# A change to a kernel

A Trainium2 kernel in Tile. Each change is traced through the code before it is run; then its result is given, and at the end why.

## The inputs

From the reference program:

~~~python
D_MODEL = 2048
BATCH = 1
SEQ = 256
DEPTH = 2
N_EVEN = (DEPTH + 1) // 2
N_ODD = DEPTH // 2
BRANCH = D_MODEL
MIX_WIDTH = 2 * BRANCH
A_HEAD_DIM = 128
A_HEADS = BRANCH // A_HEAD_DIM
A_CHUNK = 32
B_GROUPS = 8
B_GROUP_DIM = BRANCH // B_GROUPS
C_CONV = 3
D_HEAD_DIM = 64
D_HEADS = BRANCH // D_HEAD_DIM
D_GROUPS = 4
D_HPG = D_HEADS // D_GROUPS
D_STATE = 128
D_CONV = 3
D_CHUNK = 64
D_XBC = BRANCH + 2 * D_GROUPS * D_STATE
EPS = 1e-6
EV_SIZES = (BRANCH, BRANCH, BRANCH, BRANCH, BRANCH, BRANCH, BRANCH)
OD_SIZES = (BRANCH, BRANCH, BRANCH, BRANCH, BRANCH, D_XBC, 2 * D_HEADS)
EV_COLS = sum(EV_SIZES)
OD_COLS = sum(OD_SIZES)
kernel_name = "hybrid_hgrn2_fnet_shortconv_ssd_encoder"
_drawn_inputs = setup_inputs
def setup_inputs(seed: int = 0) -> dict:
    key = jax.random.key(seed)
    ks = jax.random.split(key, 18)
    f32 = jnp.float32
    nrm = lambda k, shape, s: jax.random.normal(k, shape, f32) * s
    dt_init = jnp.exp(jax.random.uniform(ks[14], (N_ODD, 2, D_HEADS), f32)
                      * (np.log(0.1) - np.log(0.001)) + np.log(0.001))
    return {
        "x": nrm(ks[0], (BATCH, SEQ, D_MODEL), 1.0),
        "norm_w": 1.0 + nrm(ks[1], (DEPTH, D_MODEL), 0.02),
        "final_norm_w": 1.0 + nrm(ks[2], (D_MODEL,), 0.02),
        "ev_w_in": nrm(ks[3], (N_EVEN, D_MODEL, EV_COLS), D_MODEL ** -0.5),
        "ev_w_out": nrm(ks[4], (N_EVEN, MIX_WIDTH, D_MODEL), MIX_WIDTH ** -0.5),
        "hgrn_lb_logits": nrm(ks[5], (DEPTH + 1, BRANCH), 0.1),
        "hgrn_norm_w": 1.0 + nrm(ks[6], (N_EVEN, BRANCH), 0.02),
        "fnet_w": nrm(ks[7], (N_EVEN, B_GROUPS, B_GROUP_DIM, B_GROUP_DIM), B_GROUP_DIM ** -0.5),
        "fnet_b": nrm(ks[8], (N_EVEN, BRANCH), 0.01),
        "od_w_in": nrm(ks[9], (N_ODD, D_MODEL, OD_COLS), D_MODEL ** -0.5),
        "od_w_out": nrm(ks[10], (N_ODD, MIX_WIDTH, D_MODEL), MIX_WIDTH ** -0.5),
        "sconv_w": nrm(ks[11], (N_ODD, C_CONV, BRANCH), C_CONV ** -0.5),
        "ssd_conv_w": nrm(ks[12], (N_ODD, D_CONV, D_XBC), D_CONV ** -0.5),
        "ssd_conv_b": nrm(ks[13], (N_ODD, D_XBC), 0.01),
        "ssd_dt_bias": dt_init + jnp.log(-jnp.expm1(-dt_init)),
        "ssd_a_log": jnp.log(jax.random.uniform(ks[15], (N_ODD, 2, D_HEADS), f32, 1.0, 16.0)),
        "ssd_d": 1.0 + nrm(ks[16], (N_ODD, D_HEADS), 0.1),
        "ssd_norm_w": 1.0 + nrm(ks[17], (N_ODD, BRANCH), 0.02),
    }
def setup_inputs(seed=0):
    import zlib
    import numpy as np
    out = dict(_drawn_inputs(seed))
    spreads = {}
    factors = {'final_norm_w': 7.647,
     'hgrn_norm_w': 5.823,
     'fnet_b': 25.534,
     'ssd_conv_b': 7.334,
     'ssd_norm_w': 19.548}
    for name, (base, spread) in spreads.items():
        noise = np.random.default_rng([zlib.crc32(name.encode()), seed]).standard_normal(out[name].shape)
        drawn = base * np.exp(spread * noise) if base else spread * noise
        out[name] = __import__('jax').numpy.asarray(drawn.astype(out[name].dtype))
    for name, factor in factors.items():
        out[name] = (out[name] * factor).astype(out[name].dtype)
    return out
~~~

## The kernel

This version passes the check below.

~~~python
from contextlib import ExitStack
import numpy as np
import concourse.bass as bass
from concourse import mybir
from concourse._compat import with_exitstack
F32 = mybir.dt.float32
F32R = mybir.dt.float32r
U32 = mybir.dt.uint32
AF = mybir.ActivationFunctionType
ALU = mybir.AluOpType
ADD, SUB, MUL, MIN, MAX = ALU.add, ALU.subtract, ALU.mult, ALU.min, ALU.max
P = 128
D = 2048
L = 256
KT = D // P
EPS = 1e-6
NC, NS = P + 1, P - 1
BIG = 2.0 ** 62
TINY = 2.0 ** -62
PCOL = {}
_n = 0
for _k, _w in (("nw0", 16), ("nw1", 16), ("fnw", 16), ("lb0", 16), ("lb1", 16), ("lb2", 16),
               ("hnw", 16), ("fb", 16), ("sc0", 16), ("sc1", 16), ("sc2", 16), ("cw0", 24),
               ("cw1", 24), ("cw2", 24), ("cb", 24), ("dsk", 16), ("snw", 16), ("f0", 16), ("f128", 16),
               ("dtb", 1), ("alog", 1)):
    PCOL[_k] = _n
    _n += _w
NPAR = -(-_n // 32) * 32
CCOL = {}
_n = 0
for _k, _w in (("ident", 128), ("o2048", 128)):
    CCOL[_k] = _n
    _n += _w
NCON = _n
ACOL = {}
_n = 0
for _k, _w in (("rf", 256), ("rb", 256), ("mf", 128), ("mb", 128), ("ml", 128),
               ("tc", 256), ("cl", 2 * NC), ("sl", 2 * NS)):
    ACOL[_k] = _n
    _n += _w
NACON = _n
def sub(t, off, dims):
    return bass.AP(t.tensor, t.offset + off, [t.ap[0]] + [tuple(d) for d in dims])
@with_exitstack
def encoder_kernel(ctx: ExitStack, tc, xT, xN, w_ev, w_evo, w_od, w_odo, fw, fnr, par, con, acon, tric, outN):
    nc = tc.nc
    V, S, PE = nc.vector, nc.scalar, nc.tensor
    cpool = ctx.enter_context(tc.tile_pool(name="cpool", bufs=1))
    wpool = ctx.enter_context(tc.tile_pool(name="wpool", bufs=1))
    tp = ctx.enter_context(tc.tile_pool(name="tp", bufs=1))
    sp = ctx.enter_context(tc.tile_pool(name="sp", bufs=1))
    ps = ctx.enter_context(tc.tile_pool(name="ps", bufs=1, space=bass.MemoryType.PSUM))
    dpool = ctx.enter_context(tc.tile_pool(name="dpool", bufs=1, space=bass.MemoryType.DRAM))
    S.preload_act_table_set("natural_log_exp_and_others")
    parT = cpool.tile([P, NPAR], F32, tag="par", name="parT")
    conT = cpool.tile([P, NCON], F32, tag="con", name="conT")
    xx = cpool.tile([P, KT, 2, L], F32R, tag="xx", name="xx")
    mm = cpool.tile([P, 2 * KT, 2, L], F32R, tag="mm", name="mm")
    epsT = sp.tile([P, 1], F32, tag="eps", name="epsT")
    x1d = dpool.tile([2, P, D], F32, tag="x1d", name="x1d")
    rd = dpool.tile([64, L], F32, tag="rd", name="rd")
    def pcol(name, i):
        return parT[:, PCOL[name] + i:PCOL[name] + i + 1]
    def ccon(name):
        return conT[:, CCOL[name]:CCOL[name] + 128]
    lpool, N2, NPM = [], 8, 4
    def t1(name, n=L):
        return tp.tile([P, n], F32, tag="t1", name=name, bufs=18)
    def t2(name, shape=(2, L)):
        return lpool[0].tile([P, *shape], F32, tag="t2", name=name, bufs=N2)
    def psum(tag, name, bufs, shape=(512,)):
        return ps.tile([P, *shape], F32, tag=tag, name=name, bufs=bufs)
    def pmain(name):
        return psum("pm", name, NPM)
    def paux(name, shape=(512,)):
        return psum("px", name, 8 - NPM, shape)
    halves = [(src, i, h) for src, n in ((w_ev, 112), (w_evo, 32), (w_od, 105), (w_odo, 32))
              for i in range(n) for h in range(2)]
    n = 2 * (112 + 32)
    halves[n + 1], halves[n + 2] = halves[n + 2], halves[n + 1]
    loaded, ready, waiting = {}, {}, []
    state = {"load": 0, "next": 0, "use": 0}
    HK = KT // 2
    NRAW, NHL, AHEAD = 5, 3, 4
    endp = []
    def load():
        n = state["load"]
        state["load"] = n + 1
        src, i, h = halves[n]
        raw = wpool.tile([P, HK * P], F32, tag=f"raw{n % NRAW}", name=f"raw{n}")
        nc.sync.dma_start(out=raw, in_=src[i][:, h * HK * P:(h + 1) * HK * P])
        loaded[n] = raw
    def fetch():
        n = state["next"]
        state["next"] = n + 1
        if n >= state["load"]:
            load()
        raw = loaded.pop(n)
        kept = n - (len(halves) - 8)
        i = n % NHL if kept < 0 else kept % (2 * NHL)
        pool = wpool if i < NHL else endp[0]
        hi = pool.tile([P, HK * P], F32R, tag=f"hi{i}", name=f"hi{n}")
        lo = pool.tile([P, HK * P], F32R, tag=f"lo{i}", name=f"lo{n}")
        S.activation(hi, raw, AF.Copy)
        V.tensor_tensor(lo, raw, hi.bitcast(F32), SUB)
        ready[n] = (hi, lo)
    def later(n, fn):
        waiting.append((state["use"] + n, len(waiting), fn))
    def due(upto):
        while True:
            now = [w for w in waiting if w is not None and w[0] <= upto]
            if not now:
                return
            w = min(now)
            waiting[w[1]] = None
            w[2]()
    def flush():
        due(1 << 30)
    def half():
        n = state["use"]
        due(n)
        while state["next"] <= min(n + AHEAD, len(halves) - 1):
            fetch()
        state["use"] = n + 1
        return ready.pop(n)
    def gemm_half(out, a, k0, first, last):
        hi, lo = half()
        for k in range(HK):
            PE.matmul(out, lhsT=hi[:, k * P:(k + 1) * P], rhs=a[:, k0 + k].rearrange("p s n -> p (s n)"),
                      start=(first and k == 0), stop=False)
        for k in range(HK):
            PE.matmul(out[:, :L], lhsT=lo[:, k * P:(k + 1) * P], rhs=a[:, k0 + k, 0], start=False,
                      stop=(last and k == HK - 1))
    def gemm(out, a):
        for h in range(2):
            gemm_half(out, a, h * HK, h == 0, h == 1)
    def tproduct(outs, a, k0, n, lag=0):
        def one(b, u, w2, parts):
            for part in parts:
                for k in range(2):
                    for s_ in range(2 - part):
                        PE.matmul(outs[b], lhsT=a[:, k0 + 2 * u + k, s_, b * P:(b + 1) * P],
                                  rhs=w2[part][:, k * 4 * P:(k + 1) * 4 * P],
                                  start=(u == 0 and part == 0 and k == 0 and s_ == 0),
                                  stop=(u == n - 1 and part == 1 and k == 1))
        kept = []
        for u in range(n + lag):
            if u < n:
                kept.append(half())
            if lag:
                for b, v in ((0, u), (1, u - lag)):
                    if 0 <= v < n:
                        one(b, v, kept[v], (0, 1))
            else:
                for part in range(2):
                    for b in range(2):
                        one(b, u, kept[u], (part,))
    def proj(name):
        p = pmain(name)
        gemm(p, xx)
        return p
    def total(name, p):
        u = t1(f"{name}_u")
        S.activation(u, p[:, L:], AF.Copy)
        V.tensor_tensor(u, p[:, :L], u, ADD)
        return u
    def scaled(out, name, p, by):
        n = out.shape[0]
        V.tensor_tensor(out, total(name, p)[:n], by[:n], MUL)
    def split_by(dst, src, w=None):
        if w is None:
            S.activation(dst[:, 0], src, AF.Copy)
            V.tensor_tensor(dst[:, 1], src, dst[:, 0].bitcast(F32), SUB)
        else:
            S.activation(dst[:, 0], src, AF.Copy, scale=w)
            V.scalar_tensor_tensor(dst[:, 1], src, w, dst[:, 0].bitcast(F32), MUL, SUB)
    def rsqrt(name, ms, n):
        pool = tp if n > 8 else sp
        r = pool.tile([P, n], F32, tag=f"rs{n}", name=f"{name}_r", bufs=2)
        t = pool.tile([P, n], F32, tag=f"rs{n}", name=f"{name}_t", bufs=2)
        S.activation(t, ms, AF.Ln, bias=epsT)
        S.activation(r, t, AF.Exp, scale=-0.5)
        V.tensor_tensor(t, r, r, MUL)
        V.scalar_tensor_tensor(t, ms, EPS, t, ADD, MUL)
        V.tensor_scalar(t, t, -0.5, 1.5, MUL, ADD)
        o = pool.tile([P, n], F32, tag=f"{name}_rs", name=f"{name}_rs")
        V.tensor_tensor(o, r, t, MUL)
        return o
    def row_rstd(name, sq):
        p = paux(f"{name}_ms")
        PE.matmul(p[:, :L], lhsT=ccon("o2048"), rhs=sq, start=True, stop=True)
        return rsqrt(name, p[:, :L], L)
    def silu(name, z):
        e = t1(f"{name}_e")
        S.activation(e, z, AF.Exp, scale=-1.0)
        V.tensor_scalar(e, e, BIG, None, MIN)
        S.activation(e, e, AF.Ln, bias=1.0)
        S.activation(e, e, AF.Exp, scale=-1.0)
        V.tensor_tensor(e, e, z, MUL)
        return e
    lay = ExitStack()
    ap_ = lay.enter_context(tc.tile_pool(name="ap", bufs=1))
    lpool.append(ap_)
    nc.sync.dma_start(out=parT, in_=par)
    V.memset(epsT, EPS)
    xcs = []
    for c in range(8):
        if c % 2 == 0:
            load()
        xc = t2(f"x{c}")
        nc.sync.dma_start(out=xc, in_=xT[:, 2 * c:2 * c + 2, :])
        xcs.append(xc)
    for c in range(8):
        if c % 2 == 0:
            fetch()
        for k in range(2):
            split_by(xx[:, 2 * c + k], xcs[c][:, k, :], pcol("nw0", 2 * c + k))
    rs = {}
    def norm0():
        for c in range(8):
            S.activation(xcs[c], xcs[c], AF.Square)
        for n in (4, 2, 1):
            for c in range(n):
                V.tensor_tensor(xcs[c], xcs[c], xcs[c + n], ADD)
        rs["sq"] = t1("sq_x")
        V.tensor_tensor(rs["sq"], xcs[0][:, 0, :], xcs[0][:, 1, :], ADD)
    def norm0b():
        sqs = rs["sq"]
        rs[0] = row_rstd("n0", sqs)
        pt = paux("n0_tok")
        for b in range(2):
            PE.matmul(pt[:, b:b + 1], lhsT=sqs[:, b * P:(b + 1) * P], rhs=ccon("o2048")[:, 0:1],
                      start=True, stop=True)
        rs["tok"] = rsqrt("n0t", pt[:, 0:2], 2)
    later(5, norm0)
    later(8, norm0b)
    with lay:
        acT = ap_.tile([P, NACON], F32, tag="acon", name="acT")
        later(3, lambda: nc.sync.dma_start(out=conT, in_=con))
        later(8, lambda: nc.sync.dma_start(out=acT, in_=acon))
        def ac(name, n):
            return acT[:, ACOL[name]:ACOL[name] + n]
        lbT = sp.tile([P, 16], F32, tag="lb", name="lbT")
        omT = sp.tile([P, 16], F32, tag="om", name="omT")
        g3 = [parT[:, PCOL[f"lb{i}"]:PCOL[f"lb{i}"] + 16] for i in range(3)]
        lbm = sp.tile([P, 16], F32, tag="lbm", name="lbm")
        lbe = sp.tile([P, 3, 16], F32, tag="lbe", name="lbe")
        V.tensor_tensor(lbm, g3[0], g3[1], MAX)
        V.tensor_tensor(lbm, lbm, g3[2], MAX)
        for i in range(3):
            V.tensor_tensor(lbe[:, i, :], g3[i], lbm, SUB)
        S.activation(lbe, lbe, AF.Exp)
        V.tensor_tensor(lbm, lbe[:, 1, :], lbe[:, 2, :], ADD)
        V.tensor_tensor(omT, lbe[:, 0, :], lbm, ADD)
        V.reciprocal(omT, omT)
        V.tensor_tensor(lbT, lbe[:, 0, :], omT, MUL)
        V.tensor_scalar(omT, lbT, -1.0, 1.0, MUL, ADD)
        T1 = [ap_.tile([P, 2, P], F32, tag=f"T1{i}", name=f"T1_{i}") for i in range(2)]
        T2 = [ap_.tile([P, 2, P], F32, tag=f"T2{i}", name=f"T2_{i}") for i in range(2)]
        for t in T1 + T2:
            nc.gpsimd.memset(t, 0.0)
        def hgrn(h, q, Z, v, vo):
            E = t2(f"E{h}")
            S.activation(E, Z, AF.Exp, scale=-1.0)
            V.tensor_scalar(E, E, BIG, None, MIN)
            SG = t2(f"S{h}")
            S.activation(SG, E, AF.Ln, bias=1.0)
            S.activation(SG, SG, AF.Exp, scale=-1.0)
            V.tensor_tensor(E, E, SG, MUL)
            G = t2(f"G{h}")
            S.activation(G, SG, AF.Ln, bias=lbT[:, h:h + 1], scale=omT[:, h:h + 1])
            B = t2(f"B{h}")
            V.tensor_tensor_scan(B[:, 0, :], ac("rf", L), G[:, 0, :], 0.0, MUL, ADD)
            V.tensor_tensor_scan(B[:, 1, ::-1], ac("rb", L)[:, ::-1], G[:, 1, ::-1], 0.0, MUL, ADD)
            DD = t2(f"D{h}")
            V.tensor_tensor(DD.rearrange("p d (c t) -> p d c t", t=64),
                            B.rearrange("p d (c t) -> p d c t", t=64),
                            sub(B, 31, [(257, 2), (64, 4), (0, 64)]), SUB)
            sm = sp.tile([P, 8], F32, tag="sm8", name=f"sm{h}", bufs=2)
            V.tensor_tensor(sm.rearrange("p (d c) -> p d c", d=2), sub(B, 63, [(193, 2), (64, 4)]),
                            sub(B, 31, [(257, 2), (64, 4)]), SUB)
            ar = sp.tile([P, 16], F32, tag="ar", name=f"ar{h}", bufs=2)
            V.tensor_copy(sub(ar, 0, [(2, 2), (1, 2)]), sub(B, 288, [(128, 2), (-193, 2)]))
            V.tensor_copy(sub(ar, 4, [(2, 2), (1, 2)]), sub(sm, 0, [(2, 2), (5, 2)]))
            V.tensor_copy(sub(ar, 9, [(1, 2)]), sub(B, 352, [(-193, 2)]))
            V.tensor_tensor(sub(ar, 8, [(3, 2)]), sub(B, 288, [(-65, 2)]), sub(B, 320, [(-129, 2)]), ADD)
            V.tensor_copy(sub(ar, 13, [(1, 2)]), sub(sm, 1, [(5, 2)]))
            V.tensor_tensor(sub(ar, 12, [(3, 2)]), sub(sm, 0, [(7, 2)]), sub(B, 127, [(257, 2)]), ADD)
            S.activation(ar, ar, AF.Exp)
            DQ = t2(f"DQ{h}")
            S.activation(DQ, DD, AF.Exp)
            S.activation(DD, DD, AF.Exp, scale=-1.0)
            V.tensor_tensor(DQ, DQ, q.unsqueeze(1).to_broadcast([P, 2, L]), MUL)
            V.scalar_tensor_tensor(DD, E, omT[:, h:h + 1], DD, MUL, MUL)
            Q64, K64 = t1(f"q64_{h}"), t1(f"k64_{h}")
            Q28, K28 = t1(f"q28_{h}"), t1(f"k28_{h}")
            for o, src, off, s1, s2, col in ((Q64, DQ, 256, 128, -192, 0), (K64, DD, 0, 128, 320, 4),
                                             (Q28, DQ, 256, -128, 64, 8), (K28, DD, 0, 384, 64, 12)):
                V.tensor_tensor(o.rearrange("p (a b t) -> p a b t", a=2, b=2),
                                sub(src, off, [(s1, 2), (s2, 2), (1, 64)]),
                                sub(ar, col, [(2, 2), (1, 2), (0, 64)]), MUL)
            r = {}
            def scores():
                pa = paux(f"sa{h}", (4, P))
                pb = paux(f"sb{h}", (4, P))
                for b in range(2):
                    c = slice(b * P, (b + 1) * P)
                    PE.matmul(pa[:, b, :], lhsT=DD[:, 0, c], rhs=DQ[:, 0, c], start=True, stop=True)
                    PE.matmul(pa[:, 2 + b, :], lhsT=DD[:, 1, c], rhs=DQ[:, 1, c], start=True, stop=True)
                for b in range(2):
                    c = slice(b * P, (b + 1) * P)
                    n = slice((1 - b) * P, (2 - b) * P)
                    PE.matmul(pb[:, b, :], lhsT=K64[:, c], rhs=Q64[:, c], start=True, stop=True)
                    PE.matmul(pb[:, 3 - b, :], lhsT=K28[:, c], rhs=Q28[:, n], start=True, stop=True)
                a, bb = T1[h % 2], T2[h % 2]
                msk = lambda n: ac(n, P).bitcast(U32).unsqueeze(1).to_broadcast([P, 2, P])
                V.copy_predicated(a, msk("mf"), pa[:, 0:2, :])
                V.copy_predicated(bb, msk("mb"), pa[:, 2:4, :])
                V.copy_predicated(a, msk("ml"), pb[:, 0:2, :])
                ST = t2(f"ST{h}", (4, P))
                S.activation(ST[:, 1:3, :], pb[:, 2:4, :], AF.Copy)
                V.tensor_tensor(ST[:, 0:4:3, :], a, bb, ADD)
                r["ST"] = ST
            def values():
                po = paux(f"po{h}", (2, P))
                for i in range(2):
                    for j in range(2):
                        PE.matmul(po[:, i, :], lhsT=r["ST"][:, 2 * i + j, :], rhs=v[:, j, vo:vo + P],
                                  start=(j == 0), stop=(j == 1))
                ss = sp.tile([P, 2], F32, tag="ss", name=f"ss{h}", bufs=2)
                on = t1(f"on{h}")
                for i in range(2):
                    S.activation(on[:, i * P:(i + 1) * P], po[:, i, :], AF.Square, accum_out=ss[:, i:i + 1])
                S.activation(ss, ss, AF.Ln, bias=epsT, scale=1.0 / P)
                S.activation(ss, ss, AF.Exp, scale=-0.5)
                for i in range(2):
                    S.activation(on[:, i * P:(i + 1) * P], po[:, i, :], AF.Copy, scale=ss[:, i:i + 1])
                r["on"] = on
            def norm():
                pt = paux(f"pt{h}", (2, P))
                for i in range(2):
                    PE.transpose(pt[:, i, :], r["on"][:, i * P:(i + 1) * P], ccon("ident"))
                r["o"] = pt.rearrange("p i n -> p (i n)")
            later(6, scores)
            later(10, values)
            later(12, norm)
            return r
        def evac(name, p):
            z = t1(name)
            scaled(z, name, p, rs[0])
            return z
        def fourier(g, pu):
            fwT = ap_.tile([P, 2, L], F32, tag="fw", name=f"fw{g}", bufs=2)
            nc.sync.dma_start(out=fwT, in_=fw[g])
            fd = sp.tile([P, 2], F32, tag="fd", name=f"fd{g}", bufs=2)
            V.tensor_tensor(fd, parT[:, PCOL["f128"] + 2 * g:PCOL["f128"] + 2 * g + 2],
                            parT[:, PCOL["f0"] + 2 * g:PCOL["f0"] + 2 * g + 2], SUB)
            fwf = t2(f"fwf{g}")
            V.tensor_tensor(fwf[:, 0, :], fwT[:, 0, :], fwT[:, 1, :], ADD)
            V.tensor_tensor(fwf[:, 1, :], fwT[:, 1, :], fwT[:, 0, :], SUB)
            U = t2(f"U{g}")
            for k in range(2):
                scaled(U[:, k, :], f"U{g}_{k}", pu[k], rs[0])
            F = t2(f"F{g}")
            V.tensor_tensor(F[:, 0, :], U[:, 0, :], U[:, 1, :], ADD)
            V.tensor_tensor(F[:, 1, :], U[:, 0, :], U[:, 1, :], SUB)
            tcv = ac("tc", 256)
            clv, slv = ac("cl", 2 * NC).rearrange("p (b n) -> p b n", b=2), ac("sl", 2 * NS).rearrange("p (b n) -> p b n", b=2)
            r = {}
            def channels():
                pp = paux(f"fp{g}", (2, 2, P))
                for lp in range(2):
                    for cp in range(2):
                        PE.matmul(pp[:, lp, cp, :], lhsT=F[:, cp, lp * P:(lp + 1) * P],
                                  rhs=tcv[:, cp * P:(cp + 1) * P], start=True, stop=True)
                Pt = t2(f"fP{g}", (2, 2, 2, 64))
                for lp in range(2):
                    S.activation(Pt[:, lp].rearrange("p h c n -> p c h n"),
                                 pp[:, lp].rearrange("p c (h n) -> p c h n", h=2), AF.Copy)
                r["P"] = Pt
            def positions():
                pm = paux(f"fm{g}")
                for o, n, h, tab, one in ((0, NC, 0, clv, False), (NC, NS, 1, slv, False), (L, NC, 1, clv, True)):
                    for lb in range(2):
                        w = r["P"][:, lb].rearrange("p h c n -> p h (c n)")[:, h, :]
                        if one:
                            w = w[:, 0:1].to_broadcast([P, P])
                        PE.matmul(pm[:, o:o + n], lhsT=w, rhs=tab[:, lb, :], start=(lb == 0), stop=(lb == 1))
                M = t1(f"fM{g}")
                S.activation(M, pm[:, :L], AF.Copy)
                V.memset(M[0:1, NC:L], 0.0)
                y = t2(f"fY{g}")
                for db in range(2):
                    S.activation(y[:, db, 0:NC], pm[:, L:L + NC], AF.Identity, bias=pcol("fb", 2 * g + db),
                                 scale=fd[:, db:db + 1])
                r["M"], r["y"] = M, y
            def mapped():
                M = r["M"]
                py = paux(f"fy{g}", (2, L))
                for db in range(2):
                    d = slice(db * P, (db + 1) * P)
                    PE.matmul(py[:, db, :NC], lhsT=fwf[:, 0, d], rhs=M[:, :NC], start=True, stop=True)
                    PE.matmul(py[:, db, NC:], lhsT=fwf[:, 1, d], rhs=M[:, NC:L], start=True, stop=True)
                y = r["y"]
                V.tensor_tensor(y[:, :, 0:NC], y[:, :, 0:NC], py[:, :, :NC], ADD)
                for db in range(2):
                    r[db] = y[:, db, :]
                V.tensor_tensor(y[:, :, L - 1:P:-1], y[:, :, 1:P], py[:, :, NC:], SUB)
                V.tensor_tensor(y[:, :, 1:P], y[:, :, 1:P], py[:, :, NC:], ADD)
            later(2, channels)
            later(4, positions)
            later(5, mapped)
            return r
        for hp in range(8):
            if hp % 2 == 0:
                pv = [pmain(f"pv{hp}_{b}") for b in range(2)]
                for u in range(8):
                    hi, lo = half()
                    for k in range(2):
                        for b in range(2):
                            for n, (s_, w) in enumerate(((0, hi), (0, lo), (1, hi))):
                                PE.matmul(pv[b], lhsT=xx[:, 2 * u + k, s_, b * P:(b + 1) * P],
                                          rhs=w[:, k * 4 * P:(k + 1) * 4 * P], start=(u == 0 and k == 0 and n == 0),
                                          stop=(u == 7 and k == 1 and n == 2))
                due(state["use"])
                v = ap_.tile([P, 2, 4 * P], F32, tag="v", name=f"v{hp}", bufs=2)
                for b in range(2):
                    V.tensor_scalar(v[:, b, :], pv[b], rs["tok"][:, b:b + 1], None, MUL)
            heads = []
            for i in range(2):
                h = 2 * hp + i
                q = evac(f"q{h}", proj(f"pq{h}"))
                Z = t2(f"Z{h}")
                for d in range(2):
                    scaled(Z[:, d, :], f"Z{h}_{d}", proj(f"pz{h}_{d}"), rs[0])
                heads.append(hgrn(h, q, Z, v, (h % 4) * P))
            four = fourier(hp, [proj(f"pu{hp}_{k}") for k in range(2)])
            def gate_a(h, s, o):
                V.scalar_tensor_tensor(s, s, pcol("hnw", h), o["o"], MUL, MUL)
                split_by(mm[:, h], s)
            def gate_b(n, s, y, k):
                V.tensor_tensor(s, s, y[k], MUL)
                split_by(mm[:, n], s)
            for i in range(2):
                h = 2 * hp + i
                z = evac(f"gz{h}", proj(f"pg{h}"))
                later(2 * i + 2, lambda h=h, s=silu(f"gs{h}", z), o=heads[i]: gate_a(h, s, o))
            for k in range(2):
                z = evac(f"bz{hp}_{k}", proj(f"pbg{hp}_{k}"))
                later(0, lambda n=16 + 2 * hp + k, s=silu(f"bs{hp}_{k}", z), k=k, y=four: gate_b(n, s, y, k))
    flush()
    ss1 = sp.tile([P, 2, 4], F32, tag="ss1", name="ss1")
    ones = cpool.tile([P, P], F32, tag="ones", name="ones")
    nc.gpsimd.memset(ones, 1.0)
    op = ctx.enter_context(tc.tile_pool(name="op", bufs=1))
    def tok(name, bufs=4):
        return op.tile([P, 4 * P], F32, tag="tok", name=name, bufs=bufs)
    def x1_channels(g, x1):
        for j in range(4):
            m = 4 * g + j
            pt = paux(f"x1t{m}", (2, P))
            for b in range(2):
                PE.transpose(pt[:, b, :], x1[b][:, j * P:(j + 1) * P], ccon("ident"))
            split_by(xx[:, m], pt.rearrange("p b n -> p (b n)"), pcol("nw1", m))
    for g in range(4):
        x1 = []
        for b in range(2):
            xr = tok(f"xr{g}_{b}")
            nc.sync.dma_start(out=xr, in_=xN[b, :, g * 4 * P:(g + 1) * 4 * P])
            x1.append(xr)
        po = [pmain(f"o0_{g}_{b}") for b in range(2)]
        tproduct(po, mm, 0, 16)
        for b in range(2):
            V.tensor_tensor(x1[b], x1[b], po[b], ADD)
            nc.sync.dma_start(out=x1d[b, :, g * 4 * P:(g + 1) * 4 * P], in_=x1[b])
            s = tok(f"x1s{g}_{b}", 4)
            S.activation(s, x1[b], AF.Square, accum_out=ss1[:, b, g:g + 1])
        later(2, lambda g=g, x1=x1: x1_channels(g, x1))
    with ExitStack() as lay:
        bp = lay.enter_context(tc.tile_pool(name="bp", bufs=1))
        rs1q = bp.tile([P, L], F32, tag="rs1q", name="rs1q")
        tri = bp.tile([P, 2, P], F32, tag="tri", name="tri")
        nc.sync.dma_start(out=tri, in_=tric)
        def norm1():
            ms = sp.tile([P, 2], F32, tag="ms1", name="ms1")
            V.tensor_reduce(ms, ss1, mybir.AxisListType.X, ADD)
            V.tensor_scalar(ms, ms, 1.0 / D, None, MUL)
            r = rsqrt("n1", ms, 2)
            dia = t1("dia")
            for b in range(2):
                V.tensor_scalar(dia[:, b * P:(b + 1) * P], ccon("ident"), r[:, b:b + 1], None, MUL)
            rs["dia"] = dia
        def norm1b():
            p = paux("n1_bc")
            PE.matmul(p[:, :L], lhsT=ones, rhs=rs["dia"], start=True, stop=True)
            rs[1] = bp.tile([P, L], F32, tag="rs1", name="rs1")
            S.activation(rs[1], p[:, :L], AF.Copy)
            V.tensor_tensor(rs1q, rs[1], rs[1], MUL)
        later(1, norm1)
        later(3, norm1b)
        NPADS = 3
        pads = [sp.tile([P, L + 2], F32, tag=f"pad{i}", name=f"pad{i}") for i in range(NPADS)]
        for t in pads:
            nc.gpsimd.memset(sub(t, 0, [(L + 1, 2)]), 0.0)
        npad = [0]
        def pad():
            npad[0] += 1
            return pads[npad[0] % NPADS]
        def conv(name, pd, w, j, bias=None):
            y = t1(name)
            if bias is None:
                S.activation(y, pd[:, 1:L + 1], AF.Copy, scale=pcol(w + "1", j))
            else:
                S.activation(y, pd[:, 1:L + 1], AF.Identity, scale=pcol(w + "1", j), bias=bias)
            V.scalar_tensor_tensor(y, pd[:, 0:L], pcol(w + "0", j), y, MUL, ADD)
            V.scalar_tensor_tensor(y, pd[:, 2:L + 2], pcol(w + "2", j), y, MUL, ADD)
            return y
        def xbc(name, j, p=None):
            pd = pad()
            scaled(pd[:, 1:L + 1], f"p{name}", proj(f"p{name}") if p is None else p, rs[1])
            y = conv(name, pd, "cw", j, bias=pcol("cb", j))
            s = silu(f"{name}s", y)
            return s
        H2 = 64
        dtp, first_b = pmain("pdt"), pmain("pB0")
        for h in range(2):
            for out in (dtp, first_b):
                gemm_half(out, xx, h * HK, h == 0, h == 1)
        xd, ee, rr, r2, dt, la, sc, rw = [t1(f"dt_{n}")[:H2] for n in ("x", "e", "r", "r2", "dt", "la", "sc", "rw")]
        aneg = sp.tile([H2, 1], F32, tag="aneg", name="aneg")
        on = bp.tile([H2, P], F32, tag="on", name="on")
        nc.gpsimd.memset(on, 1.0)
        nc.gpsimd.memset(rw, 0.0)
        def steps_a():
            V.tensor_scalar(xd, xd, parT[:H2, PCOL["dtb"]:PCOL["dtb"] + 1], None, ADD)
            V.tensor_scalar(ee, xd, -1.0, None, MUL)
            V.tensor_tensor(ee, ee, xd, MIN)
            S.activation(ee, ee, AF.Exp)
            S.activation(aneg, parT[:H2, PCOL["alog"]:PCOL["alog"] + 1], AF.Exp)
            V.tensor_scalar(rr, ee, 2.0, None, ADD)
            V.reciprocal(rr, rr)
            V.tensor_tensor(rr, rr, ee, MUL)
            V.tensor_tensor(r2, rr, rr, MUL)
            V.tensor_scalar(ee, r2, 2.0 / 17, 2.0 / 15, MUL, ADD)
        def steps_b(ns):
            for n in ns:
                V.tensor_tensor(ee, ee, r2, MUL)
                V.tensor_scalar(ee, ee, 2.0 / n, None, ADD)
        def steps_c():
            V.tensor_tensor(ee, ee, rr, MUL)
            V.scalar_tensor_tensor(dt, xd, 0.0, ee, MAX, ADD)
            V.tensor_scalar(la, dt, aneg, -1.0, MUL, MUL)
            V.tensor_tensor_scan(sc[:, P:L], on, la[:, P:L], 0.0, MUL, ADD)
            V.tensor_tensor_scan(sc[:, P - 1::-1], on, la[:, P - 1::-1], 0.0, MUL, ADD)
            V.tensor_copy(rw[:32, P:L], sc[:32, P:L])
            V.tensor_scalar(rw[:32, 0:P - 1], sc[:32, 1:P], -1.0, None, MUL)
            V.tensor_scalar(rw[32:H2, P + 1:L], sc[32:H2, P:L - 1], -1.0, None, MUL)
            V.tensor_copy(rw[32:H2, 0:P], sc[32:H2, 0:P])
            nc.sync.dma_start(out=rd, in_=rw)
        scaled(xd, "dt", dtp, rs[1])
        DT = 14
        later(DT - 8, steps_a)
        for i, ns in enumerate(((13,), (11, 9), (7, 5), (3, 1))):
            later(DT - 6 + i, lambda ns=ns: steps_b(ns))
        later(DT, steps_c)
        ldt = bp.tile([P, 2, H2], F32, tag="ldt", name="ldt")
        bj = bp.tile([P, 2, H2], F32, tag="bj", name="bj")
        def steps():
            pr = paux("dt_t", (2, 2, H2))
            for b in range(2):
                c = slice(b * P, (b + 1) * P)
                PE.transpose(pr[:, 0, b, :], rw[:, c], ccon("ident")[:H2, :H2])
                PE.transpose(pr[:, 1, b, :], dt[:, c], ccon("ident")[:H2, :H2])
            V.tensor_scalar(ldt, pr[:, 1, :, :], TINY, None, MAX)
            S.activation(ldt, ldt, AF.Ln)
            V.tensor_tensor(bj, ldt, pr[:, 0, :, :], SUB)
        later(DT + 4, steps)
        sqd = bp.tile([P, L], F32, tag="sqd", name="sqd")
        def ssd_pair(t, cb, xs):
            r = {}
            def weights():
                px = paux(f"xt{t}", (2, P))
                for b in range(2):
                    PE.transpose(px[:, b, :], xs[:, b * P:(b + 1) * P], ccon("ident"))
                xj = t1(f"xj{t}")
                S.activation(xj, px.rearrange("p b n -> p (b n)"), AF.Copy)
                r["x"] = xj
                for i in range(2):
                    h = 2 * t + i
                    ab = bp.tile([P, 2, L], F32, tag="ab", name=f"ab{h}", bufs=4)
                    for d in range(2):
                        nc.sync.dma_start(out=ab[:, d, :], in_=rd[32 * d + h:32 * d + h + 1, :].partition_broadcast(P))
                    e = bp.tile([P, 768], F32, tag="e3", name=f"e{h}", bufs=4)
                    for o, n, src, b, d in ((0, 256, ab[:, 0, :], 0, 0), (256, 256, ab[:, 1, :], 1, 1),
                                            (512, 128, ab[:, 1, 0:P], 0, 1), (640, 128, ab[:, 0, P:L], 1, 0)):
                        c = 32 * d + h
                        V.tensor_scalar(e[:, o:o + n], src, bj[:, b, c:c + 1], ldt[:, b, c:c + 1], ADD, MIN)
                    S.activation(e, e, AF.Exp)
                    V.tensor_tensor(e, e, cb, MUL)
                    dg = sub(e, 0, [(384, 2), (1, P)])
                    V.tensor_tensor(dg, dg, e[:, 512:768].rearrange("p (b n) -> p b n", b=2), ADD)
                    r[i] = e
            def outputs():
                py = paux(f"py{t}")
                for i in range(2):
                    for b in range(2):
                        PE.matmul(py[64 * i:64 * i + 64, :L], lhsT=r["x"][:, b * P + 64 * i:b * P + 64 * i + 64],
                                  rhs=r[i][:, b * L:(b + 1) * L], start=(b == 0), stop=(b == 1))
                V.scalar_tensor_tensor(xs, xs, pcol("dsk", t), py[:, :L], MUL, ADD)
                V.tensor_tensor(xs, xs, r["z"], MUL)
                s = t1(f"ysq{t}")
                S.activation(s, xs, AF.Square)
                if t == 0:
                    V.tensor_copy(sqd, s)
                else:
                    V.tensor_tensor(sqd, sqd, s, ADD)
                split_by(mm[:, KT + t], xs, pcol("snw", t))
            later(6, weights)
            later(11, outputs)
            return r
        def gconv(t):
            ci = t1(f"ci{t}")
            scaled(ci, f"pci{t}", proj(f"pci{t}"), rs1q)
            pd = pad()
            scaled(pd[:, 1:L + 1], f"pcc{t}", proj(f"pcc{t}"), ci)
            y = conv(f"cv{t}", pd, "sc", t)
            b_ = t1(f"cb_{t}")
            scaled(b_, f"pcb{t}", proj(f"pcb{t}"), rs[1])
            V.tensor_tensor(y, y, b_, MUL)
            z = t1(f"cz{t}")
            scaled(z, f"pcg{t}", proj(f"pcg{t}"), rs[1])
            s = silu(f"cs{t}", z)
            V.tensor_tensor(s, s, y, MUL)
            split_by(mm[:, t], s)
        for g in range(4):
            Bt = xbc(f"B{g}", 16 + g, first_b if g == 0 else None)
            Ct = xbc(f"C{g}", 20 + g)
            cb = bp.tile([P, 768], F32, tag="cb", name=f"cb{g}", bufs=2)
            def products(g=g, Bt=Bt, Ct=Ct, cb=cb):
                pc = [paux(f"cb{g}_{b}") for b in range(2)]
                for b in range(2):
                    PE.matmul(pc[b][:, :L], lhsT=Bt[:, b * P:(b + 1) * P], rhs=Ct, start=True, stop=True)
                for o, b, c, m in ((0, 0, 0, 0), (128, 0, P, None), (256, 1, 0, None), (384, 1, P, 1),
                                   (512, 0, 0, 1), (640, 1, P, 0)):
                    if m is None:
                        S.activation(cb[:, o:o + P], pc[b][:, c:c + P], AF.Copy)
                    else:
                        V.tensor_tensor(cb[:, o:o + P], pc[b][:, c:c + P], tri[:, m, :], MUL)
            later(4, products)
            for t in range(4 * g, 4 * g + 4):
                if t == 0:
                    gconv(t)
                xs = xbc(f"x{t}", t)
                pair = ssd_pair(t, cb, xs)
                z = t1(f"z{t}")
                scaled(z, f"pz{t}", proj(f"pz{t}"), rs[1])
                pair["z"] = silu(f"zs{t}", z)
                if t > 0:
                    gconv(t)
        flush()
        pt = paux("nd_tok")
        for b in range(2):
            PE.matmul(pt[:, b:b + 1], lhsT=sqd[:, b * P:(b + 1) * P], rhs=ccon("o2048")[:, 0:1], start=True, stop=True)
        rsd = rsqrt("nd", pt[:, 0:2], 2)
    fin = ctx.enter_context(tc.tile_pool(name="fin", bufs=1))
    xf = cpool.tile([P, KT, 2, L], F32, tag="xx", name="xf").rearrange("p a b c -> p (a b c)")
    x2, fnT = xf[:, :2 * D].rearrange("p (b n) -> p b n", b=2), xf[:, 2 * D:3 * D]
    nc.sync.dma_start(out=fnT, in_=fnr.partition_broadcast(P))
    endp.append(fin)
    ss2 = sp.tile([P, 2, 4], F32, tag="ss2", name="ss2")
    cols = lambda g: slice(g * 4 * P, (g + 1) * 4 * P)
    def close(g, b):
        v = x2[:, b, cols(g)]
        V.tensor_tensor(v, v, pC[b], ADD)
        s = tok(f"x2s{g}_{b}")
        S.activation(s, v, AF.Square, accum_out=ss2[:, b, g:g + 1])
        if g < 3:
            V.tensor_tensor(v, v, fnT[:, cols(g)], MUL)
            return
        ms = sp.tile([P, 1], F32, tag="ms2", name=f"ms2_{b}", bufs=2)
        V.tensor_reduce(ms, ss2[:, b, :], mybir.AxisListType.X, ADD)
        V.tensor_scalar(ms, ms, 1.0 / D, None, MUL)
        r = rsqrt(f"n2_{b}", ms, 1)
        V.scalar_tensor_tensor(v, v, r, fnT[:, cols(3)], MUL, MUL)
        nc.sync.dma_start(out=outN[b, :, cols(3)], in_=v)
        for e in range(3):
            w = x2[:, b, cols(e)]
            if e == 1:
                V.tensor_scalar(w, w, r, None, MUL)
            else:
                S.activation(w, w, AF.Copy, scale=r)
            nc.sync.dma_start(out=outN[b, :, cols(e)], in_=w)
    for g in range(4):
        pD = [pmain(f"oD{g}_{b}") for b in range(2)]
        pC = [pmain(f"oC{g}_{b}") for b in range(2)]
        for b in range(2):
            nc.sync.dma_start(out=x2[:, b, cols(g)], in_=x1d[b, :, cols(g)])
        tproduct(pD, mm, KT, 8)
        for b in range(2):
            v = x2[:, b, cols(g)]
            V.scalar_tensor_tensor(v, pD[b], rsd[:, b:b + 1], v, MUL, ADD)
        tproduct(pC, mm, 0, 8, lag=3 if g == 3 else 0)
        for b in range(2):
            close(g, b)
def cols_tile(w):
    K, N = w.shape
    return np.ascontiguousarray(w.reshape(K // P, P, N // P, P).transpose(2, 1, 0, 3)).reshape(N // P, P, K)
def constants():
    con = np.zeros((P, NCON), np.float32)
    i = np.arange(P)
    con[:, CCOL["ident"]:CCOL["ident"] + P] = np.eye(P)
    con[:, CCOL["o2048"]:CCOL["o2048"] + P] = 1.0 / D
    tri = np.ascontiguousarray(np.stack([i[:, None] <= i[None, :], i[:, None] >= i[None, :]], axis=1)
                               .astype(np.float32))
    ac = np.zeros((P, NACON), np.float32)
    t = np.arange(L)
    ac[:, ACOL["rf"]:ACOL["rf"] + L] = t % 64 != 0
    ac[:, ACOL["rb"]:ACOL["rb"] + L] = t % 64 != 63
    same = (i[:, None] // 64) == (i[None, :] // 64)
    ac[:, ACOL["mf"]:ACOL["mf"] + P] = same & (i[:, None] <= i[None, :])
    ac[:, ACOL["mb"]:ACOL["mb"] + P] = same & (i[:, None] >= i[None, :])
    ac[:, ACOL["ml"]:ACOL["ml"] + P] = ~same
    m = np.arange(P)
    ang = lambda f: 2 * np.pi * ((m[:, None] * np.asarray(f)[None, :]) % L) / L
    ev, od = np.arange(0, P, 2), np.arange(1, P, 2)
    ce, se, alt = np.cos(ang(ev)), np.sin(ang(ev)), (-1.0) ** m
    ce[:, 0], se[:, 0] = (1 + alt) / 2, (alt - 1) / 2
    put = lambda n, v: ac.__setitem__((slice(None), slice(ACOL[n], ACOL[n] + v.shape[1])), v / 16)
    put("tc", np.concatenate([ce, se, np.cos(ang(od)), np.sin(ang(od))], axis=1))
    pos = lambda lb, f: 2 * np.pi * (((m + lb * P)[:, None] * f[None, :]) % L) / L
    put("cl", np.concatenate([np.cos(pos(lb, np.arange(0, NC))) for lb in range(2)], axis=1))
    put("sl", np.concatenate([np.sin(pos(lb, np.arange(1, P))) for lb in range(2)], axis=1))
    return con, ac, tri
def kernel(**inputs):
    import concourse.bacc as _bacc
    import concourse.tile as _tile
    from concourse.bass_utils import run_bass_kernel_spmd as _run
    a = {k: np.asarray(v) for k, v in inputs.items()}
    col = lambda v: np.ascontiguousarray(v.reshape(-1, P).T)
    padc = lambda v: np.concatenate([v.reshape(-1), np.zeros(P - v.size, v.dtype)]).reshape(P, 1)
    xT = np.ascontiguousarray(a["x"][0].T.reshape(KT, P, L).transpose(1, 0, 2))
    sc, cw, lb = a["sconv_w"][0], a["ssd_conv_w"][0], a["hgrn_lb_logits"]
    par = np.concatenate(
        [col(a["norm_w"][0]), col(a["norm_w"][1]), col(a["final_norm_w"]), col(lb[0]), col(lb[1]), col(lb[2]),
         col(a["hgrn_norm_w"][0]), col(a["fnet_b"][0]), col(sc[0]), col(sc[1]), col(sc[2]), col(cw[0]),
         col(cw[1]), col(cw[2]), col(a["ssd_conv_b"][0]), col(np.repeat(a["ssd_d"][0], 64)),
         col(a["ssd_norm_w"][0]), col(a["fnet_w"][0][:, 0]), col(a["fnet_w"][0][:, P]), padc(a["ssd_dt_bias"]), padc(a["ssd_a_log"])], axis=1)
    par = np.pad(par, ((0, 0), (0, NPAR - par.shape[1])))
    w = a["ev_w_in"][0]
    B = cols_tile(w)
    q, i_, ff, fb, g, u, bg = (B[16 * n:16 * n + 16] for n in range(7))
    ev = []
    for hp in range(8):
        if hp % 2 == 0:
            v = w[:, D + 256 * hp:D + 256 * hp + 512].reshape(4, 4, P, 512).transpose(0, 2, 1, 3).reshape(4, P, D)
            ev += list(v)
        for h in (2 * hp, 2 * hp + 1):
            ev += [q[h], ff[h], fb[h]]
        ev += [u[2 * hp], u[2 * hp + 1], g[2 * hp], g[2 * hp + 1], bg[2 * hp], bg[2 * hp + 1]]
    w_ev = np.stack(ev)
    w = a["od_w_in"][0]
    B = cols_tile(np.concatenate([w, np.zeros((D, 64), w.dtype)], axis=1))
    ci, cb, cc, cg, z, xs = (B[16 * n:16 * n + 16] for n in range(6))
    bm, cm, dt = B[96:100], B[100:104], B[104]
    od = [dt]
    for g in range(4):
        od += [bm[g], cm[g]]
        for t in range(4 * g, 4 * g + 4):
            c = [ci[t], cc[t], cb[t], cg[t]]
            od += c + [xs[t], z[t]] if t == 0 else [xs[t], z[t]] + c
    w_od = np.stack(od)
    def outs(w, order):
        B = w.reshape(2, 4, 4, P, 4, 512).transpose(4, 0, 1, 3, 2, 5)[:, order]
        return np.ascontiguousarray(B).reshape(2 * KT, P, D)
    w_evo = outs(a["ev_w_out"][0], [0, 1])
    w_odo = outs(a["od_w_out"][0], [1, 0])
    lo_ = np.concatenate([np.arange(0, P, 2), np.arange(1, P, 2)])
    hi_ = np.where(lo_ == 0, P, L - lo_)
    fwr = np.ascontiguousarray(np.stack([a["fnet_w"][0][:, lo_], a["fnet_w"][0][:, hi_]], axis=2))
    con, acon, tric = constants()
    xN = np.ascontiguousarray(a["x"][0].reshape(2, P, D))
    fnr = np.ascontiguousarray(a["final_norm_w"].reshape(1, D))
    host = {"xT": xT, "xN": xN, "w_ev": w_ev, "w_evo": w_evo, "w_od": w_od, "w_odo": w_odo,
            "fw": fwr, "fnr": fnr, "par": par, "con": con, "acon": acon, "tric": tric}
    nc = _bacc.Bacc("TRN2", target_bir_lowering=False, num_devices=1)
    arrays, args = {}, []
    for name, v in host.items():
        arrays[f"in_{name}"] = v
        args.append(nc.dram_tensor(f"in_{name}", v.shape, mybir.dt.from_np(v.dtype), kind="ExternalInput").ap())
    args.append(nc.dram_tensor("out_0", (2, P, D), F32, kind="ExternalOutput").ap())
    with _tile.TileContext(nc) as tc:
        encoder_kernel(tc, *args)
    r = _run(nc, [arrays], core_ids=[0])
    o = r.results[0]["out_0"]
    return np.ascontiguousarray(o).reshape(1, L, D)
~~~

## The check

Each version is built for the chip and then run in the instruction-level simulator with its race detector on. The run must end, and the outputs must be finite and agree with the reference within bounds. A version can fail by a data race, a semaphore race, a deadlock, NaN or inf, wrong values, a read of memory that it has not written, or a refusal by the build. The simulator fills memory that was never written with NaN and refuses most reads of bytes that still belong to an earlier tile. Tile gives a tile its slot at its first write; tiles of one tag take their slots in the order in which the code first writes them, while other ready work may be reordered; a deadlock over slots is found when the kernel is built. The race detector takes semaphore waits and drains, with what follows from them, as order. Queue order serves between TensorE's matmuls and transposes, except in the row-tile case below; on another engine it does not order a compute instruction's write after an earlier compute instruction's read, whatever the distance. It also counts as data races, when nothing orders them, two engines on one PSUM bank and 32-partition quadrant, reads included; two matmuls from different row tiles of one tiling mode into one bank and quadrant; and two Pool instructions in which different Q7 cores both read or both write the same 16 partitions, the cores being counted from each operand's start partition. A wait on an engine's compute instruction covers its earlier compute instructions. Most reads of SBUF or PSUM bytes last written under another tensor's name are refused, padding included.

## Change 1, to the kernel above

~~~diff
--- before.py
+++ after.py
@@ -52,6 +52,7 @@
     ps = ctx.enter_context(tc.tile_pool(name="ps", bufs=1, space=bass.MemoryType.PSUM))
     dpool = ctx.enter_context(tc.tile_pool(name="dpool", bufs=1, space=bass.MemoryType.DRAM))
     S.preload_act_table_set("natural_log_exp_and_others")
+    sp.tile([P, 56], F32, tag="fill", name="fill")
     parT = cpool.tile([P, NPAR], F32, tag="par", name="parT")
     conT = cpool.tile([P, NCON], F32, tag="con", name="conT")
     xx = cpool.tile([P, KT, 2, L], F32R, tag="xx", name="xx")
~~~

### Trace

1. The diff has one hunk. It adds `sp.tile([P, 56], F32, tag="fill", name="fill")` after the table preload. It touches the SBUF pool `sp` (`bufs=1`) with a new tag `fill`, shape [128, 56] fp32. No PSUM bank, semaphore, index or instruction changes.

2. Who writes or reads `fill`? The call's result is bound to no name, so no line can use it. The string `"fill"` is no other tile's tag. No read of unwritten bytes arises, and no engine gains an instruction or neighbour.

3. Can the slot deadlock? Tile gives a slot at the first write, and `fill` has none. It is alone on its tag, so no tile waits for that slot. Whether the builder accepts a tile never accessed is not in the printed lines; the verdict does not rest on it.

4. Size: 56 × 4 = 224 bytes per partition, already a multiple of 32. Does SBUF have that room? The Trainium skill, "SBUF — State Buffer", gives 224 KiB active less 16 KiB of descriptor scratch, about 208 KiB = 212,992 bytes. The pools look large, so they are added up.

5. `cpool`: `PCOL` has 15 names of 16 (240), 4 of 24 (96) and 2 of 1, total 338, so `NPAR` = 352 and `parT` = 1,408. `conT` 256 × 4 = 1,024. `xx` 16·2·256·4 = 32,768 (`xf` shares the tag, same size). `mm` 65,536. `ones` 512. Sum 101,248.

6. `wpool`: 5 raw tiles and 3 + 3 hi/lo tiles of 1024 × 4 = 4,096 each: 45,056. `tp`: `t1` 18 × 1,024 = 18,432; `rs256` 2,048; `n0_rs` 1,024; sum 21,504.

7. `sp` before the change, each slot rounded up to 32 bytes: `eps` 32; `rs2` 64; `n0t_rs` 32; `lb`, `om`, `lbm` 192; `lbe` 192; `sm8` 64; `ar` 128; `ss` 64; `fd` 64; `ss1` 32; `ms1` 32; `n1_rs` 32; three pads of 1,032 → 1,056, so 3,168; `aneg` 32; `nd_rs` 32; `ss2` 32; `ms2` 64; `rs1` 64; `n2_0_rs`, `n2_1_rs` 64. Sum 4,384. With `fill` reserved: 4,608. The pools open throughout then total 101,248 + 45,056 + 21,504 + 4,608 = 172,416.

8. Even layer, pool `ap`: `t2` is sized to its largest tile, `ST` (4·128) or (2·256) or `fP` (2·2·2·64), all 512 floats, so 8 × 2,048 = 16,384. `NACON` = 256·2 + 128·3 + 256 + 258 + 254 = 1,664, so 6,656. `T1`, `T2` 4,096; `fw` 4,096; `v` 2 × 4,096 = 8,192. Sum 39,424. Peak 211,840, which is 1,152 under 212,992.

9. Odd layer: `ap` is released at the end of `with lay:`. `op` 4 × 2,048 = 8,192. `bp`: `rs1q` 1,024; `tri` 1,024; `rs1` 1,024; `on` 512; `ldt`, `bj` 1,024; `sqd` 1,024; `ab` 4 × 2,048 = 8,192; `e3` 4 × 3,072 = 12,288; `cb` 6,144. Sum 32,256. Peak 172,416 + 8,192 + 32,256 = 212,864.

10. That is 128 bytes under 212,992; before the change the margin was 352. The 224 bytes fit if the limit is exactly 212,992 and the padding is 32 bytes. The skill page states the limit as approximate. A further reserve of more than 128 bytes, or coarser padding of the 28 small slots, would overflow; the printed lines do not give either figure.

11. Final phase: `bp` is closed; `fin` holds `hi3..5`, `lo3..5`, 6 × 4,096 = 24,576. Total 172,416 + 8,192 + 24,576 = 205,184, with 7,808 to spare.

12. Do shifted addresses matter? Other `sp` tags and the later pools `ap`, `op`, `bp`, `fin` may move by 224 bytes, a multiple of 32, so fp32 alignment holds. `sub` builds from `t.tensor` and `t.offset`, so it follows the tile. `sub(B, 31, [(257, 2), (64, 4), ...])` reaches 31 + 257 + 192 = 480 < 512, and `sub(t, 0, [(L + 1, 2)])` reaches 257 < 258: both stay inside their tiles. `op` and `bp` shift together with `ap`, so their overlap with released `ap` bytes is unchanged, and Tile orders that reuse.

13. Weighing: no instruction, wait or value changes, so races, NaN and wrong values have no source. There is no new access; the riskiest item is the 224-byte reservation against the odd-layer peak, set by `e = bp.tile([P, 768], ..., bufs=4)` and its neighbours, which the sum closes at 212,864 ≤ 212,992. A refusal for space is the first failure to expect if the usable size is slightly lower. The forecast is a pass on a thin margin.

Verdict before the run: it passes the check (chance of passing: 62 in 100).

### Result

The version was refused by the build.

~~~text
ValueError: Not enough space for pool "bp" with 31.5 kb per partition, max_allocated=0 in MemoryType.SB. There was 31.46875 kb per partition left
  Pool allocated at kernel.py:481
  line 793, in kernel: encoder_kernel(tc, *args)
~~~

## Trying a fix

The message says that pool `bp` needs 31.5 kb per partition, which is 32,256 bytes and agrees with step 9, while 31.46875 kb, 32,224 bytes, was left. The shortfall is 32 bytes. The added `sp.tile([P, 56], F32, tag="fill", name="fill")` reserves 224 bytes although nothing accesses it; without it 32,448 bytes would be left and `bp` would fit. A repair has to give back at least 32 bytes while `fill` keeps its 56 columns. Several small slots would do, but `bp` holds a plain duplicate: `on`, [64, 128] of 1.0, costs 512 bytes per partition, and `ones` in `cpool` already holds 1.0 in [128, 128] and is never written again. Its first 64 rows can serve both scans.

~~~diff
--- before.py
+++ after.py
@@ -530,6 +530,5 @@
         xd, ee, rr, r2, dt, la, sc, rw = [t1(f"dt_{n}")[:H2] for n in ("x", "e", "r", "r2", "dt", "la", "sc", "rw")]
         aneg = sp.tile([H2, 1], F32, tag="aneg", name="aneg")
-        on = bp.tile([H2, P], F32, tag="on", name="on")
-        nc.gpsimd.memset(on, 1.0)
+        on = ones[:H2]
         nc.gpsimd.memset(rw, 0.0)
         def steps_a():
~~~

Pool `bp` shrinks from 32,256 to 31,744 bytes, against 32,224 left, so 480 bytes stay spare. The scans in `steps_c` read the same values in the same shape from partition 0, and `ones` is written before the odd layer. `fin` needs less room than `op`'s remaining neighbours left to `bp`. The remaining risk is small: a shared read of `ones` by the scans and the `n1_bc` matmul, and a shifted layout or schedule once one memset is gone. Chance of passing: 95 in 100.

The patched version passed the check.

The run confirms that the patched version builds and passes in the simulator; it was not run on a chip. The patch cures the fault for the check: `bp` needs 512 bytes less, and `fill` keeps its 56 columns. It gives up only the separate copy of ones and its memset, and adds no order beyond the scans' wait for `ones`. The run does not print the 480 spare bytes, which remain arithmetic.

## Why change 1 failed

The build refuses a pool that does not fit the SBUF bytes left per partition; the message itself shows this rule. A tile that no line writes still counts: the kernel without `fill` builds, and this one does not. Before the change, a margin of likely 192 bytes protected these lines.

The pools open when `bp` is entered sum to 101,248 + 45,056 + 21,504 + 4,608 + 8,192 = 180,608. Together with what the build reports as left, that implies 212,832 usable bytes, 160 below the approximate 208 KiB (212,992) of the Trainium skill, "SBUF — State Buffer". Where those 160 bytes go is not printed.

On a chip. The build refuses this version, so no program exists and nothing reaches a chip.

The trace in hindsight. The sums of steps 5 to 9 recount correctly. Step 13 went wrong: "which the sum closes at 212,864 ≤ 212,992". It named a refusal for space as the first failure to expect, but rested its forecast on the page's approximate figure, although step 10 had written "The skill page states the limit as approximate".

Step 10's margins of 128 and 352 were really −32 and likely 192. The spare figures of steps 8 and 11, 1,152 and 7,808, rest on the same 212,992 and fall to 992 and 7,648 against the implied 212,832; neither changes the outcome.

The exact limit is not printed. The code did show that the passing kernel proves room only up to 212,640 bytes, that the change asks for 212,864, and that only 128 bytes separated this from a rounded ceiling. Space was also the change's only effect, so nothing closed the suspicion and a refusal deserved more weight than the pass.

To carry over. When a change adds an SBUF tile, even one never written, count it in its pool and compare the new peak with the largest total known to build. A margin of about a hundred bytes against an approximate 208 KiB does not close the question of space.
